# A change to a kernel

A Trainium2 kernel in raw Bass. Each change is traced through the code before it is run; then its result is given, and at the end why.

## The inputs

From the reference program:

~~~python
D_MODEL = 2048
BATCH = 1
SEQ = 256
DEPTH = 2
SSM_GROUP = 16
SSM_STATE = 64
SSM_GROUPS = D_MODEL // SSM_GROUP
HEAD_DIM = 128
N_HEADS = D_MODEL // HEAD_DIM
D_FF = 11 * D_MODEL // 4
CONV_WIDTH = 3
BLOCK_Q = 128
N_A_LAYERS = max(1, DEPTH // 2)
N_B_LAYERS = DEPTH - N_A_LAYERS
N_MOD = 6
NORM_EPS = 1e-6
STEP_MIN = 1e-3
STEP_MAX = 1e-1
FORGET_BIAS_MEAN = 3.0
kernel_name = "yoco_s5_fox_convffn_adaln"
~~~

The reference program's inputs, by name, type and shape:

~~~text
x: float32 [1, 256, 2048]
c: float32 [1, 2048]
mod_w: float32 [2, 2048, 12288]
mod_b: float32 [2, 12288]
norm_mix_g: float32 [2, 2048]
norm_ffn_g: float32 [2, 2048]
ssm_w_in: float32 [1, 2048, 2048]
ssm_log_step: float32 [1, 128]
ssm_a_re: float32 [1, 128, 64]
ssm_a_im: float32 [1, 128, 64]
ssm_b_re: float32 [1, 128, 64, 16]
ssm_b_im: float32 [1, 128, 64, 16]
ssm_c_re: float32 [1, 128, 16, 64]
ssm_c_im: float32 [1, 128, 16, 64]
ssm_d: float32 [1, 128, 16]
ssm_glu_w: float32 [1, 2048, 2048]
ssm_glu_b: float32 [1, 2048]
ssm_w_out: float32 [1, 2048, 2048]
kv_mod_w: float32 [2048, 4096]
kv_mod_b: float32 [4096]
kv_norm_g: float32 [2048]
kv_w: float32 [2048, 4112]
forget_b: float32 [16]
attn_w_q: float32 [1, 2048, 2048]
attn_w_out: float32 [1, 2048, 2048]
ffn_w_up: float32 [2, 2048, 11264]
ffn_conv_w: float32 [2, 3, 11264]
ffn_conv_b: float32 [2, 11264]
ffn_w_down: float32 [2, 5632, 2048]
final_norm_g: float32 [2048]
~~~

## The kernel

This version passes the check below. Parts that the changes do not touch are left out, as marked.

~~~python
from contextlib import ExitStack
import concourse.bass as bass
from concourse import mybir
F32 = mybir.dt.float32
F32R = mybir.dt.float32r
ALU = mybir.AluOpType
ACT = mybir.ActivationFunctionType
AX_X = mybir.AxisListType.X
P = 128
D = 2048
S = 256
KT = D // P
TB = S // P
FF = 11 * D // 4
FT = FF // P
HEADS = 16
GROUPS, STATE, GW = 128, 64, 16
# ... lines 18 to 21 left out
ROUND = 12582912.0
TWO_PI_1 = 6.28125
# ... lines 24 to 30 stand in the diff
GU = KT // UK
DU = FT // UK
SH_M0, SC_M0, G_M0, SH_F0, SC_F0, G_F0, SH_KV, SC_KV, SH_M1, SC_M1, G_M1, SH_F1, SC_F1, G_F1 = range(14)
U_IN = 0
U_GLU = U_IN + 2 * GU
U_OUT = U_GLU + 2 * GU
U_UP0 = U_OUT + 2 * GU
U_DOWN0 = U_UP0 + 11 * GU
U_K = U_DOWN0 + 2 * DU
U_V = U_K + 2 * GU
U_Q = U_V + 2 * GU
U_AO = U_Q + 2 * GU
U_UP1 = U_AO + 2 * GU
U_DOWN1 = U_UP1 + 11 * GU
U_END = U_DOWN1 + 2 * DU
XG = KT
XD0 = XG + 2 * GU + KT
XD1 = XD0 + 2 * DU + 3 * KT
# ... lines 49 to 59 stand in the diff
            emit(i * step, j)
def trunk(nc, x, c, mod_w, mod_b, norm_mix_g, norm_ffn_g, ssm_w_in, ssm_log_step, ssm_a_re, ssm_a_im,
# ... lines 62 to 65 left out
    with ctx:
        top = [16512]
        def sb(name, shape, dt=F32, at=None):
            n = 2 if dt == mybir.dt.bfloat16 else 4
            for d in shape[1:]:
                n *= d
            if at is None:
                at = top[0]
                top[0] += (n + 31) // 32 * 32
# ... lines 75 to 83 stand in the diff
        h = sb("h", [P, 2, KT, S], F32R)
        big_at = top[0]
        big = sb("big", [P, 3, KT, S])
        acc_at = top[0]
        mod_acc = sb("mod_acc", [P, D])
        ones = sb("ones", [P, P])
# ... lines 90 to 96 left out
        cT = sb("cT", [P, KT])
        half_pi = sb("half_pi", [P, 1])
        eps = sb("eps", [P, 1])
        scr_at = top[0]
# ... lines 101 to 103 left out
        def gain(n, kt=None):
            return gains[:, n * KT:(n + 1) * KT] if kt is None else gains[:, n * KT + kt:n * KT + kt + 1]
        u_t = big[:, 0]
# ... lines 107 to 109 left out
        ffg = sb("ffg", [P, 48, S], at=big_at)
# ... lines 111 to 122 left out
        prod = sb("prod", [P, 4, 2, S], at=scr_at)
        yb = sb("yb", [P, 2, S], at=scr_at + 8192)
# ... lines 125 to 130 stand in the diff
        fc = sb("fc", [P, 4, S], at=scr_at + 1536)
        fw_raw = sb("fw_raw", [P, KT, HEADS], at=scr_at + 5632)
# ... lines 133 to 135 left out
        att = sb("att", [P, 4, 384], at=scr_at + 5632)
        att_t = sb("att_t", [P, 2, 384], at=scr_at + 5632 + 6144)
# ... lines 138 to 144 stand in the diff
        x_loaded, nat_loaded, ab_loaded, bc_loaded, fw_loaded = (
            sem("x_loaded"), sem("nat_loaded"), sem("ab_loaded"), sem("bc_loaded"), sem("fw_loaded"))
        consts, silu_done, rest_loaded, b_loaded, c_loaded = (
            sem("consts"), sem("silu_done"), sem("rest_loaded"), sem("b_loaded"), sem("c_loaded"))
        prep_red, gs_done, fc_zero, iota_done, zhi_done, zlo_done, x_out, copied, f_act = (
            sem("prep_red"), sem("gs_done"), sem("fc_zero"), sem("iota_done"), sem("zhi_done"), sem("zlo_done"), sem("x_out"), sem("copied"), sem("f_act"))
        turned, turned_out = sem("turned"), sem("turned_out")
        prep_act, prep_dve, bar_done = sem("prep_act"), sem("prep_dve"), sem("bar_done")
# ... lines 153 to 159 stand in the diff
        s_sg, s_zg = sem("s_sg"), sem("s_zg")
        conv_act, conv_1, conv_2, silu_c, ffg_done = (
            sem("conv_act"), sem("conv_1"), sem("conv_2"), sem("silu_c"), sem("ffg_done"))
        fw_split, f_sum, f_evac, f_turn, f_step, f_cum, sel_done, mask_done = (
            sem(n) for n in ("fw_split", "f_sum", "f_evac", "f_turn", "f_step", "f_cum", "sel_done", "mask_done"))
        a_s, a_masked, a_max, a_neg, a_exp, a_rec, a_p, a_t, a_tc, a_o, a_ohi, a_olo = (
            sem(f"a_{n}") for n in ("s", "masked", "max", "neg", "exp", "rec", "p", "t", "tc", "o", "ohi", "olo"))
        o_scaled, o_turned, o_copied, stored = sem("o_scaled"), sem("o_turned"), sem("o_copied"), sem("stored")
        block = ctx.enter_context(nc.Block())
        def rows(w):
            return w.rearrange("(t p) n -> p t n", p=P)
        w_in_v, glu_v, w_out_v = rows(ssm_w_in[0]), rows(ssm_glu_w[0]), rows(ssm_w_out[0])
# ... lines 172 to 174 left out
        mod_v = [rows(mod_w[0]), rows(kv_mod_w), rows(mod_w[1])]
        def mod_section(s):
            return (0, s) if s < SH_KV else (1, s - SH_KV) if s < SH_M1 else (2, s - SH_M1)
# ... lines 178 to 191 stand in the diff
            def load_pair(wv, col, base, s=None):
                for g in range(2):
                    def one(k, j):
                        load_w(lambda r: wv[:, bass.ds(k * UK + (j * UK + r), 1), col + UC * g:col + UC * (g + 1)], base + GU * g + j, k)
                        if s is not None:
                            load_m(s, GU * g + j, k)
# ... lines 198 to 204 left out
            def load_down(layer, base, sections=None):
                for g in range(2):
                    def one(k, j, m):
                        load_w(lambda r: down_v[layer][:, bass.ds(k * UK + (j * UK + r), 1), UC * g:UC * (g + 1)], base + DU * g + j, k)
                        if m:
                            load_m(sections[g], j, k)
# ... lines 211 to 233 stand in the diff
                load_up(0, i + 1, U_UP0 + 16, i * 16, s=(SH_KV, i))
            with sp.Fori(0, 2) as i:
# ... lines 236 to 251 left out
        N_BATCH = 30
        @block.gpsimd
        def _(pool):
# ... lines 255 to 287 left out
            pool.wait_ge(turned_out, N_BATCH)
            s5(0)
            with pool.Fori(1, 8) as m:
                s5(m)
            def gate(g, base):
                pool.wait_ge(silu_c, g + (base + 1))
                pool.tensor_tensor(ffg[:, bass.ds(g * 4, 4)], conv[:, 0:4], conv[:, 4:8], ALU.mult).then_inc(ffg_done, 1)
            with pool.Fori(0, 11) as g:
                gate(g, 0)
            pool.wait_ge(ffg_done, 11)
            pool.memset(fc[:, :, :], 0.0).then_inc(fc_zero, 1)
# ... lines 299 to 312 left out
        def _(act):
# ... lines 314 to 366 left out
                    turn_out(B_CT + 4 * n + b, c_t[:, n, 4 * b:4 * b + 4].rearrange("p t s -> p (t s)"), scale=(1.0, -1.0)[n])
            for n in range(2):
# ... lines 369 to 382 stand in the diff
                act.wait_ge(mod_ready, shift + 1)
                def one(k, j):
                    act.wait_ge(scaled, k + (KT * n + j + 1))
# ... lines 386 to 399 stand in the diff
                def f(g):
                    act.wait_ge(w_used, base + GU * (g + 1))
                    src = psum[:, 4 * g:4 * g + 4]
                    if len(dst(g).shape) == 4:
# ... lines 404 to 413 stand in the diff
                ge(act, s_prod, m * 8 + 2 * (q - 1))
                act.wait_ge(s_r, m * 4 + (q + 1))
# ... lines 416 to 420 left out
            def s5(m):
# ... lines 422 to 424 left out
                act.activation(u_t[:, bass.ds(m * 2, 2)], yb[:, :], ACT.Gelu_apprx_tanh).then_inc(s_g, 1)
            s5(0)
# ... lines 427 to 439 stand in the diff
                        t = 4 * b + j
                        act.activation(big[:, 1, 8 * g + t], psum[:, 4 * g + t // 2, S * (t % 2):S * (t % 2 + 1)], ACT.Sigmoid,
                                       bias=gain(GLUB, 8 * g + t)).then_inc(s_sg, 1)
                for b in range(2):
# ... lines 444 to 453 stand in the diff
                    act.wait_ge(w_used, g * GU + (up_base + GU))
                    for t in range(8):
                        tile = g * 4 + (t if t < 4 else t - 4 + FT)
                        a = act.activation(conv[:, t], psum[:, bank + t // 2, S * (t % 2):S * (t % 2 + 1)], ACT.Identity,
# ... lines 458 to 492 stand in the diff
            plain_pair(U_K, copy_out(U_K, 2, lambda g: big[:, 0, 8 * g:8 * g + 8].rearrange("p (b t) s -> p b (t s)", b=4)))
            plain_pair(U_V, copy_out(U_V, 4, lambda g: v_nat[:, :, UC * g:UC * g + UC].rearrange("p t (b n) -> p t b n", b=2)))
# ... lines 495 to 502 left out
            def heads(i):
# ... lines 504 to 509 left out
                for e in range(4):
                    act.wait_ge(a_t, i * 4 + (e + 1))
                    ge(act, a_o, i * 4 + (e - 1))
                    act.activation(att_t[:, e % 2], psum[:, 4 + e % 2, 0:384], ACT.Copy).then_inc(a_tc, 1)
# ... lines 514 to 516 left out
            def out_hi(i, e):
                act.wait_ge(a_o, i * 4 + (e + 1))
                act.activation(h[:, 0, bass.ds(i * 4 + e, 1)], psum[:, 6 + e % 2, 0:S].unsqueeze(1), ACT.Copy).then_inc(a_ohi, 1)
# ... lines 520 to 529 stand in the diff
        @block.vector
# ... lines 531 to 548 stand in the diff
                dve.tensor_tensor(modT[:, bass.ds(sdyn + s, 1)], psum[:, bank, 0:KT].unsqueeze(1),
# ... lines 550 to 567 stand in the diff
            mod_add(SH_M0, 1)
            RE, IM, DRE, DIM, MAG, TURN, SIN, COS, K1, K2, FR, FI = range(12)
            seen = [0]
            def pd(ins):
                ins.then_inc(prep_dve, 1)
# ... lines 573 to 623 left out
            for n, (a, b, op) in enumerate(((0, 1, ALU.subtract), (1, 0, ALU.add))):
                if n:
                    dve.wait_ge(bar_done, 4)
                dve.tensor_tensor(b_tmp[:, 0], b_raw[:, a], f_r, ALU.mult).then_inc(bar_done, 1)
                dve.tensor_tensor(b_tmp[:, 1], b_raw[:, b], f_i, ALU.mult).then_inc(bar_done, 1)
# ... lines 629 to 631 left out
                    dve.tensor_tensor(b_bar[r, n, :, g, :], b_tmp[r, 0], b_tmp[r, 1], op).then_inc(bar_done, 1)
                mod_add(SH_M0, 6 + n)
# ... lines 634 to 643 stand in the diff
                if sums is not None:
                    i, bank = sums
# ... lines 646 to 658 left out
                def scale_x(k, j):
                    dve.scalar_tensor_tensor(out=buf[:, bass.ds(k + j, 1)], in0=xT[:, bass.ds(k + j, 1)], scalar=gain_of(k + j),
                                             in1=rstd[:, :].unsqueeze(1), op0=ALU.mult, op1=ALU.mult).then_inc(scaled, 1)
                def rest(k, j):
                    dve.wait_ge(xhi_done, k + (XN[n] + j + 1))
                    dve.scalar_tensor_tensor(out=h[:, 1, bass.ds(k + j, 1)], in0=buf[:, bass.ds(k + j, 1)],
                                             scalar=modT[:, shift, bass.ds(k + j, 1)], in1=h[:, 0, bass.ds(k + j, 1)].bitcast(F32),
                                             op0=ALU.add, op1=ALU.subtract).then_inc(xlo_done, 1)
# ... lines 667 to 686 stand in the diff
                    dve.wait_ge(w_used, base + units * (g + 1))
                    dve.wait_ge(mod_ready, section + 1)
                    for t in range(8):
# ... lines 690 to 700 stand in the diff
                dve.wait_ge(s_v, m * 4 + (q + 1))
# ... lines 702 to 750 left out
            with dve.Fori(1, 8) as m:
                s5(m)
# ... lines 753 to 759 stand in the diff
                    dve.wait_ge(s_sg, t + 4)
                    dve.tensor_tensor(big[:, 1, t:t + 4], big[:, 1, t:t + 4], big[:, 0, t:t + 4], ALU.mult).then_inc(s_zg, 1)
                for b in range(2):
# ... lines 763 to 784 stand in the diff
                norm(n, sq, scale, shift, NF0 + layer, sums)
                def taps(g, bank):
                    for b in range(4):
                        dve.wait_ge(conv_act, g * 4 + (4 * gbase + b + 1))
                        for lag, tap, done in ((1, 1, conv_1), (2, 0, conv_2)):
                            if lag == 2:
                                dve.wait_ge(conv_1, g * 4 + (4 * gbase + b + 1))
                            for t in (2 * b, 2 * b + 1):
                                tile = g * 4 + (t if t < 4 else t - 4 + FT)
                                c0 = S * (t % 2)
                                ins = dve.scalar_tensor_tensor(
                                    out=conv[:, t, lag:], in0=psum[:, bank + b, c0:c0 + S - lag],
                                    scalar=convT[:, layer, tap, bass.ds(tile, 1)], in1=conv[:, t, lag:], op0=ALU.mult, op1=ALU.add)
# ... lines 798 to 836 stand in the diff
            pair(U_K, none, SC_F1)
            pair(U_V, none, G_F1)
            dve.wait_ge(f_sum, 1)
            dve.tensor_copy(f_nat[:, :, :], psum[:, 0, 0:TB * HEADS].rearrange("p (t n) -> p t n", t=TB)).then_inc(f_evac, 1)
            dve.wait_ge(f_turn, 1)
            dve.wait_ge(fc_zero, 1)
            dve.tensor_scalar(fc[0:HEADS, 0], psum[0:HEADS, 1, 0:S], fb[:, :], None, ALU.add).then_inc(f_step, 1)
# ... lines 844 to 855 left out
            def heads(i):
# ... lines 857 to 864 left out
                for e in range(4):
# ... lines 866 to 868 left out
                    for tb, (c0, c1) in enumerate(((0, P), (P, 3 * P))):
                        ins = dve.tensor_scalar(att[:, e, c0:c1], att[:, e, c0:c1], stat[:, 2, e, tb:tb + 1], None, ALU.mult)
                    ins.then_inc(a_p, 1)
                for e in range(4):
                    dve.wait_ge(a_ohi, i * 4 + (e + 1))
                    hd = bass.ds(i * 4 + e, 1)
                    dve.tensor_tensor(h[:, 1, hd], psum[:, 6 + e % 2, 0:S].unsqueeze(1), h[:, 0, hd].bitcast(F32),
                                      ALU.subtract).then_inc(a_olo, 1)
            dve.wait_ge(mask_done, 3)
            heads(0)
# ... lines 879 to 885 stand in the diff
            mm = lambda out, a, b, start=False: pe.matmul(out, a, b, start=start, stop=False, skip_group_check=True)
            def turn(b, blocks, ready=None):
                if ready is not None:
                    pe.wait_ge(*ready)
                ge(pe, turned_out, b - 7)
                c0 = 0
                for src in blocks:
                    n = src.shape[0]
                    ins = pe.transpose(psum[0:src.shape[1], b % 8, c0:c0 + n], src, ident[0:n, 0:n])
                    c0 += n
                ins.then_inc(turned, 1)
            def mod_sum(s, bank, sdyn=0):
                pe.wait_ge(mod_used, sdyn * KT + KT * (s + 1))
                for kt in range(KT):
                    ins = mm(psum[:, bank, kt:kt + 1], mod_acc[:, P * kt:P * (kt + 1)], ones[:, 0:1], kt == 0)
# ... lines 901 to 916 left out
                                            for i in range(4)], (bar_done, 4 * n + 4))
# ... lines 918 to 934 stand in the diff
                        c0 = k * UC + P * t
                        wh, wl = w_hi[:, sl, c0:c0 + P], w_lo[:, sl, c0:c0 + P]
                        acc = psum[:, bank + t // 2, S * (t % 2):S * (t % 2 + 1)]
                        mm(acc, wh, x_hi, first and k == 0 and t % 2 == 0)
# ... lines 939 to 964 stand in the diff
                b = 4 + 2 * (q % 2)
                ge(pe, s_rotm, m * 4 + (q - 1))
                n = m * 2 + q // 2
                for part in range(2):
                    for e in range(2):
                        r = slice(32 * (2 * (q % 2) + e), 32 * (2 * (q % 2) + e) + 32)
                        ins = mm(psum[:, b + e, S * part:S * (part + 1)], b_t[r, part, n], u_t[r, n], part == 0)
                ins.then_inc(s_bu, 1)
            def outputs(m, q):
# ... lines 974 to 976 left out
                for half in range(2):
                    pe.wait_ge(s_prod, m * 8 + (2 * q + half + 1))
                    for e in range(2):
                        r = slice(32 * (2 * (q % 2) + e), 32 * (2 * (q % 2) + e) + 32)
                        for i in range(2):
                            ins = mm(psum[r, q // 2, 0:S], c_t[:, half, n, r], prod[:, 2 * half + i, e],
                                     half == 0 and i == 0)
                    ins.then_inc(s_y, 1)
# ... lines 985 to 990 left out
            pe.wait_ge(copied, 2)
# ... lines 992 to 1009 stand in the diff
                        h_group(up_base + GU * g, 4 * g, dyn=p * 16)
                    if sections:
                        mod_sum(sections[0], 0, p)
# ... lines 1013 to 1030 stand in the diff
                        acc = [psum[:, bank + 2 * tb + e] for e in range(2)]
                        wh, wl = ([w[:, sl, k * UC + 512 * e:k * UC + 512 * (e + 1)] for e in range(2)] for w in (w_hi, w_lo))
# ... lines 1033 to 1036 left out
                        for e in range(2):
                            ins = mm(acc[e], x_lo, wh[e])
# ... lines 1039 to 1058 left out
            def heads(i):
# ... lines 1060 to 1077 left out
                def values(e):
# ... lines 1079 to 1082 left out
                    mm(psum[:, 6 + e % 2, P:S], v_h[1], att_t[:, e % 2, S:3 * P]).then_inc(a_o, 1)
# ... lines 1084 to 1088 left out
            pe.wait_ge(copied, 8)
            pe.wait_ge(sel_done, 2)
# ... lines 1091 to 1099 stand in the diff
                for j in range(4):
                    ins = pe.transpose(psum[:, b % 4, P * j:P * (j + 1)], big[:, 0, 4 * (b % 4) + j, P * (b // 4):P * (b // 4 + 1)],
                                       ident[:, :])
                ins.then_inc(o_turned, 1)
# ... lines 1104 to 1122 left out
~~~

## The check

Each version is built for the chip and then run in the instruction-level simulator with its race detector on. The run must end, and the outputs must be finite and agree with the reference within bounds. A version can fail by a data race, a semaphore race, a deadlock, NaN or inf, wrong values, a read of memory that it has not written, or a refusal by the build. The simulator fills memory that was never written with NaN and refuses most reads of bytes that still belong to an earlier tile.

## Change 1, to the kernel above

~~~diff
--- before.py
+++ after.py
@@ -24,7 +24,7 @@
 TWO_PI_2 = 0.0019340515136718750
 TWO_PI_3 = 2 * PI - TWO_PI_1 - TWO_PI_2
 MASKED = -1.0e30
-NRAW, NSPLIT, NMOD = 4, 2, 2
+NW, NMOD, LEAD = 4, 2, 3
 UK = 2
 UC = 1024
 WF = UK * UC
@@ -49,11 +49,15 @@
 XN = (0, XG + 2 * GU, XD0 + 2 * DU, XD0 + 2 * DU + KT, XD0 + 2 * DU + 2 * KT)
 BANK_DOWN = (0, 4)
 PREP_DVE = 22
+FIRST = 2 * KT
 def flat(ap):
     return ap.rearrange("p a n -> p (a n)")
 def ge(eng, sem, value):
     if not (isinstance(value, int) and value <= 0):
         eng.wait_ge(sem, value)
+def ring(slots, i):
+    t = (12 if slots == 2 else 0) + 2 * (i % slots)
+    return slice(t, t + 2)
 def steps(eng, n, step, emit):
     with eng.Fori(0, n // step) as i:
         for j in range(step):
@@ -75,9 +79,11 @@
             return nc.alloc_sbuf_tensor_at(name, shape, dt, offset=at)
         def sem(name):
             return ctx.enter_context(nc.semaphore(name))
-        w_raw = sb("w_raw", [P, NRAW, WF])
-        w_hi = sb("w_hi", [P, NSPLIT, WF], F32R)
-        w_lo = sb("w_lo", [P, NSPLIT, WF], F32R)
+        raw_at = top[0]
+        w_raw = sb("w_raw", [P, NW, WF])
+        w_lo = sb("w_lo", [P, NW, WF], F32R, at=raw_at)
+        w_hi = sb("w_hi", [P, NW, WF], F32R)
+        first = sb("first", [P, NW, 2, D], at=raw_at)
         m_raw = sb("m_raw", [P, NMOD, D])
         xT = sb("xT", [P, KT, S])
         h_at = top[0]
@@ -125,6 +131,7 @@
         arg = sb("arg", [P, 2, 2, S], at=scr_at + 10240)
         prm = sb("prm", [P, 4, ST], at=scr_at + 14336)
         iota = sb("iota", [P, S], at=scr_at + 15360)
+        sqb = sb("sqb", [P, 8, S], at=scr_at + 8192)
         conv = sb("conv", [P, 8, S], at=scr_at)
         sel = sb("sel", [P, HEADS, P], at=acc_at)
         mask = sb("mask", [P, 384], at=scr_at)
@@ -138,7 +145,7 @@
         stat = sb("stat", [P, 3, 4, TB], at=scr_at + 5632 + 6144 + 3072)
         fb = sb("fb", [HEADS, 1], at=scr_at + 5632 + 6144 + 3072 + 96)
         psum = ctx.enter_context(nc.psum_tensor("psum_all", [P, 8, 512], F32))
-        w_full = [sem(f"w_full{i}") for i in range(NRAW)]
+        w_full = [sem(f"w_full{i}") for i in range(NW)]
         m_full = [sem(f"m_full{i}") for i in range(NMOD)]
         hi_done, lo_done, w_used = sem("hi_done"), sem("lo_done"), sem("w_used")
         mod_used, acc_ready, sum_ready, mod_ready = sem("mod_used"), sem("acc_ready"), sem("sum_ready"), sem("mod_ready")
@@ -153,7 +160,8 @@
         c_zero = sem("c_zero")
         sq_done, ss_done, r_done, scaled, xhi_done, xlo_done = (
             sem("sq_done"), sem("ss_done"), sem("r_done"), sem("scaled"), sem("xhi_done"), sem("xlo_done"))
-        evac = sem("evac")
+        ss_half = sem("ss_half")
+        first_full = [sem(f"first_full{i}") for i in range(NW)]
         s_v, s_k, s_r, s_abs, s_tab, s_bu = (sem(n) for n in ("s_v", "s_k", "s_r", "s_abs", "s_tab", "s_bu"))
         s_rotm, s_rota, s_z, s_prod, s_y, s_yd, s_g = (
             sem(n) for n in ("s_rotm", "s_rota", "s_z", "s_prod", "s_y", "s_yd", "s_g"))
@@ -178,14 +186,16 @@
         @block.sync
         def _(sp):
             def load_w(src, st, dyn=0):
-                if st >= NRAW:
-                    sp.wait_ge(lo_done, dyn + (st - NRAW + 1))
+                if st < NW:
+                    sp.wait_ge(mod_used, FIRST - 2 * (NW - 1 - st // 2))
+                else:
+                    sp.wait_ge(w_used, dyn + (st - NW + 1))
                 for k in range(UK):
-                    sp.dma_start(w_raw[:, st % NRAW, UC * k:UC * (k + 1)], src(k)).then_inc(w_full[st % NRAW], 16)
+                    sp.dma_start(w_raw[:, st % NW, UC * k:UC * (k + 1)], src(k)).then_inc(w_full[st % NW], 16)
             def load_m(s, kt, dyn=0, sdyn=0):
                 t, ms = mod_section(s)
                 st = KT * s + kt
-                if st >= NMOD:
+                if not (isinstance(sdyn, int) and isinstance(dyn, int)) or st >= FIRST + NMOD:
                     sp.wait_ge(mod_used, sdyn * KT + dyn + (st - NMOD + 1))
                 src = mod_v[t][:, bass.ds(dyn + kt, 1), bass.ds(sdyn * D + ms * D, D)]
                 sp.dma_start(m_raw[:, st % NMOD], src).then_inc(m_full[st % NMOD], 16)
@@ -211,23 +221,23 @@
                     steps(sp, KT, 4, lambda k, j: one(k, j, sections is not None))
                     for j in range(KT, DU):
                         one(0, j, False)
-            for kt in range(NMOD):
-                load_m(SH_M0, kt)
-            steps(sp, KT - NMOD, 2, lambda k, j: load_m(SH_M0, NMOD + j, k))
-            steps(sp, KT, 2, lambda k, j: load_m(SC_M0, j, k))
+            for n in range(FIRST // 2):
+                s, kt = n // (KT // 2), 2 * n % KT
+                ge(sp, mod_used, 2 * (n - NW + 1))
+                sp.dma_start(first[:, n % NW],
+                             mod_v[0][:, kt:kt + 2, D * s:D * (s + 1)]).then_inc(first_full[n % NW], 16)
             for j in range(2 * GU):
                 k, g = j % GU, j // GU
                 load_w(lambda r: w_in_v[:, UK * k + r, UC * g:UC * g + UC], U_IN + j)
-            for j in range(NRAW):
+            for j in range(NW):
                 load_w(lambda r: glu_v[:, UK * j + r, 0:UC], U_GLU + j)
-            steps(sp, KT, 2, lambda k, j: load_m(G_M0, j, k))
-            for j in range(NRAW, GU):
-                load_w(lambda r: glu_v[:, UK * j + r, 0:UC], U_GLU + j)
-            def glu_half(k, j):
-                load_w(lambda r: glu_v[:, bass.ds(k * UK + (j * UK + r), 1), UC:2 * UC], U_GLU + GU + j, k)
-                for e in range(2):
-                    load_m(SH_F0, 2 * j + e, k * 2)
-            steps(sp, GU, 4, glu_half)
+            for j in range(NMOD):
+                load_m(G_M0, j)
+            steps(sp, KT - NMOD, 2, lambda k, j: load_m(G_M0, NMOD + j, k))
+            for j in range(2 * GU):
+                if j >= NW:
+                    load_w(lambda r: glu_v[:, UK * (j % GU) + r, UC * (j // GU):UC * (j // GU + 1)], U_GLU + j)
+                load_m(SH_F0, j)
             load_pair(w_out_v, 0, U_OUT, SC_F0)
             load_up(0, 0, U_UP0, 0, s=(G_F0, 0))
             with sp.Fori(0, 2) as i:
@@ -369,14 +379,17 @@
                 for b in range(4):
                     turn_out(B_BT + 4 * n + b, b_t[:, n, 4 * b:4 * b + 4].rearrange("p t s -> p (t s)"))
             def hi(st, dyn=0):
-                act.wait_ge(w_full[st % NRAW], dyn * (16 * UK // NRAW) + 16 * UK * (st // NRAW + 1))
-                ge(act, w_used, dyn + (st - NSPLIT + 1))
-                act.activation(w_hi[:, st % NSPLIT], w_raw[:, st % NRAW], ACT.Copy).then_inc(hi_done, 1)
-            def squares(buf, ready):
-                act.wait_ge(*ready)
+                act.wait_ge(w_full[st % NW], dyn * (16 * UK // NW) + 16 * UK * (st // NW + 1))
+                if st < NW:
+                    act.wait_ge(mod_used, FIRST - 2 * (1 - st // 2))
+                act.activation(w_hi[:, st % NW], w_raw[:, st % NW], ACT.Copy).then_inc(hi_done, 1)
+            def squares(i, g):
+                if g:
+                    act.wait_ge(ss_half, i)
                 for b in range(4):
-                    act.activation(buf[:, 4 * b:4 * b + 4], xT[:, 4 * b:4 * b + 4], ACT.Square).then_inc(sq_done, 1)
-            def root(i, bank=7):
+                    act.wait_ge(x_out, KT * (i - 1) + 8 * g + 2 * b + 2)
+                    act.activation(sqb[:, 2 * b:2 * b + 2], xT[:, 8 * g + 2 * b:8 * g + 2 * b + 2], ACT.Square).then_inc(sq_done, 1)
+            def root(i, bank):
                 act.wait_ge(ss_done, i + 1)
                 act.activation(rstd[:, :], psum[:, bank, 0:S], ACT.Sqrt, scale=1.0 / D, bias=eps[:, :]).then_inc(r_done, 1)
             def norm_hi(buf, shift, n):
@@ -386,14 +399,14 @@
                     act.activation(h[:, 0, bass.ds(k + j, 1)], buf[:, bass.ds(k + j, 1)], ACT.Identity,
                                    bias=modT[:, shift, bass.ds(k + j, 1)]).then_inc(xhi_done, 1)
                 steps(act, KT, 4, one)
-            def ring_hi(src, unit0, i, k=0, t0=None):
-                ge(act, w_used, k + (unit0 + i - 1))
+            def ring_hi(src, unit0, i, slots, k=0, t0=None):
+                ge(act, w_used, k + (unit0 + i - slots + 1))
                 t = 2 * i if t0 is None else t0
-                act.activation(h[:, 0, 12 + 2 * (i % 2):14 + 2 * (i % 2)], src[:, bass.ds(k * 2 + t, 2)], ACT.Copy).then_inc(xhi_done, 1)
+                act.activation(h[:, 0, ring(slots, i)], src[:, bass.ds(k * 2 + t, 2)], ACT.Copy).then_inc(xhi_done, 1)
             def plain_pair(base, evac_out=None):
                 for g in range(2):
                     for j in range(GU):
-                        hi(base + GU * g + j + 2)
+                        hi(base + GU * g + j + LEAD)
                     if evac_out is not None:
                         evac_out(g)
             def copy_out(base, count, dst, scale=1.0):
@@ -404,10 +417,12 @@
                         src = src.rearrange("p (t b) n -> p t b n", t=TB)
                     act.activation(dst(g), src, ACT.Copy, scale=scale).then_inc(copied, 1)
                 return f
-            squares(big[:, 0], (turned_out, N_BATCH))
-            hi(U_IN)
-            hi(U_IN + 1)
-            root(0)
+            act.wait_ge(turned_out, N_BATCH)
+            for b in range(8):
+                act.activation(big[:, 0, 2 * b:2 * b + 2], xT[:, 2 * b:2 * b + 2], ACT.Square).then_inc(sq_done, 1)
+            for j in range(LEAD):
+                hi(U_IN + j)
+            root(0, 7)
             norm_hi(big[:, 0], SH_M0, 0)
             plain_pair(U_IN, copy_out(U_IN, 0, lambda g: u_t[:, 8 * g:8 * g + 8].rearrange("p (b t) s -> p b (t s)", b=4)))
             def tables(m, q):
@@ -427,13 +442,13 @@
             with act.Fori(1, 8) as m:
                 s5(m)
             for i in range(2):
-                ring_hi(u_t, U_GLU, i)
+                ring_hi(u_t, U_GLU, i, 2)
             for g in range(2):
                 for j in range(GU):
                     i = GU * g + j + 2
-                    hi(U_GLU + i)
+                    hi(U_GLU + i + LEAD - 2)
                     if i < 2 * GU:
-                        ring_hi(u_t, U_GLU, i, t0=2 * (i % GU))
+                        ring_hi(u_t, U_GLU, i, 2, t0=2 * (i % GU))
                 act.wait_ge(w_used, U_GLU + GU * (g + 1))
                 for b in range(2):
                     for j in range(4):
@@ -444,10 +459,9 @@
                     act.wait_ge(s_zg, 2 * g + b + 1)
                     t = 8 * g + 4 * b
                     act.activation(h[:, 0, t:t + 4], big[:, 1, t:t + 4], ACT.Copy).then_inc(zhi_done, 1)
-            plain_pair(U_OUT)
-            def ffn(layer, n, buf, sq, shift, up_base, down_base, gbase, ready):
-                squares(sq, ready)
-                root(1 if n == 1 else 3)
+            plain_pair(U_OUT, lambda g: squares(1, g))
+            def ffn(layer, n, sq, shift, up_base, down_base, gbase, n_sum):
+                root(n_sum - 1, 3)
                 norm_hi(sq, shift, n)
                 def taps(g, bank):
                     ge(act, ffg_done, g + gbase)
@@ -458,35 +472,35 @@
                                            scale=convT[:, layer, 2, bass.ds(tile, 1)], bias=convT[:, layer, 3, bass.ds(tile, 1)])
                         if t % 2:
                             a.then_inc(conv_act, 1)
-                    act.wait_ge(conv_2, g * 4 + (4 * gbase + 4))
+                    act.wait_ge(conv_2, g * 4 + (4 * gbase + 2))
                     act.activation(conv[:, 0:4], conv[:, 0:4], ACT.Silu).then_inc(silu_c, 1)
                 with act.Fori(0, 5) as p:
                     for g in range(2):
                         for j in range(GU):
-                            hi(up_base + GU * g + j + 2, p * 16)
+                            hi(up_base + GU * g + j + LEAD, p * 16)
                         taps(p * 2 + g, 4 * g)
-                for j in range(GU):
-                    hi(up_base + 10 * GU + j + 2)
+                for j in range(GU - LEAD):
+                    hi(up_base + 10 * GU + j + LEAD)
+                act.wait_ge(ffg_done, gbase + 2)
+                for i in range(LEAD):
+                    hi(down_base + i)
+                    ring_hi(ffg, down_base, i, 4)
                 taps(10, 0)
                 act.wait_ge(ffg_done, gbase + 11)
-                for i in range(2):
-                    ring_hi(ffg, down_base, i)
+                def down(i, k=0):
+                    if down_base + i < U_END:
+                        hi(down_base + i, k)
+                    if i < 2 * DU:
+                        ring_hi(ffg, down_base, i, 4, k, t0=2 * (i % DU))
                 for g in range(2):
-                    def one(k, j):
-                        i = DU * g + 2 + j
-                        hi(down_base + i, k)
-                        ring_hi(ffg, down_base, i, k, t0=4 + 2 * j)
-                    steps(act, DU - 2, 4, one)
-                    for i in (DU * (g + 1), DU * (g + 1) + 1):
-                        if down_base + i < U_END:
-                            hi(down_base + i)
-                        if g == 0:
-                            ring_hi(ffg, down_base, i, t0=2 * (i - DU))
-            ffn(0, 1, None, big[:, 2], SH_F0, U_UP0, U_DOWN0, 0, (x_out, 2))
-            squares(big[:, 0], (x_out, 4))
+                    steps(act, 16, 4, lambda k, j: down(DU * g + LEAD + j, k))
+                    for j in range(16 + LEAD, DU + LEAD):
+                        down(DU * g + j)
+                    squares(n_sum, g)
+            ffn(0, 1, big[:, 2], SH_F0, U_UP0, U_DOWN0, 0, 2)
             act.dma_start(fw_raw[:, :, :], kv_v[:, :, 2 * D:2 * D + HEADS]).then_inc(fw_loaded, 16)
             act.dma_start(fb[:, :], forget_b.rearrange("(h a) -> h a", a=1)).then_inc(fw_loaded, 16)
-            root(2)
+            root(2, 7)
             norm_hi(big[:, 0], SH_KV, 2)
             act.wait_ge(fw_loaded, 32)
             act.activation(fw_hi[:, :, :], fw_raw[:, :, :], ACT.Copy).then_inc(fw_split, 1)
@@ -520,10 +534,9 @@
             heads(0)
             with act.Fori(1, 4) as i:
                 heads(i)
-            plain_pair(U_AO)
-            ffn(1, 4, None, big[:, 2], SH_F1, U_UP1, U_DOWN1, 11, (x_out, 6))
-            squares(big[:, 0], (x_out, 8))
-            root(4)
+            plain_pair(U_AO, lambda g: squares(3, g))
+            ffn(1, 4, big[:, 2], SH_F1, U_UP1, U_DOWN1, 11, 4)
+            root(4, 7)
             for b in range(8):
                 act.wait_ge(o_turned, b + 1)
                 act.activation(out_nat[:, b // 4, 512 * (b % 4):512 * (b % 4 + 1)], psum[:, b % 4, :], ACT.Copy).then_inc(o_copied, 1)
@@ -531,18 +544,23 @@
         def _(dve):
             def lo(st, dyn=0):
                 dve.wait_ge(hi_done, dyn + (st + 1))
-                ge(dve, w_used, dyn + (st - NSPLIT + 1))
-                dve.tensor_tensor(w_lo[:, st % NSPLIT], w_raw[:, st % NRAW], w_hi[:, st % NSPLIT].bitcast(F32),
+                dve.tensor_tensor(w_lo[:, st % NW], w_raw[:, st % NW], w_hi[:, st % NW].bitcast(F32),
                                   ALU.subtract).then_inc(lo_done, 1)
             def mod_add(s, kt, dyn=0, sdyn=0):
                 st = KT * s + kt
-                dve.wait_ge(m_full[st % NMOD], sdyn * 128 + dyn * 8 + 16 * (st // NMOD + 1))
+                if s < 2:
+                    n = st // 2
+                    dve.wait_ge(first_full[n % NW], dyn * 2 + 16 * (n // NW + 1))
+                    block = first[:, n % NW, kt % 2]
+                else:
+                    dve.wait_ge(m_full[st % NMOD], sdyn * 128 + dyn * 8 + 16 * ((st - FIRST) // NMOD + 1))
+                    block = m_raw[:, st % NMOD]
                 if isinstance(dyn, int) and kt == 0:
                     ge(dve, sum_ready, sdyn + s)
-                    dve.tensor_scalar(mod_acc[:, :], m_raw[:, 0], cT[:, 0:1], None, ALU.mult).then_inc(mod_used, 1)
+                    dve.tensor_scalar(mod_acc[:, :], block, cT[:, 0:1], None, ALU.mult).then_inc(mod_used, 1)
                     return
                 dve.wait_ge(mod_used, sdyn * KT + dyn + st)
-                dve.scalar_tensor_tensor(out=mod_acc[:, :], in0=m_raw[:, st % NMOD], scalar=cT[:, bass.ds(dyn + kt, 1)],
+                dve.scalar_tensor_tensor(out=mod_acc[:, :], in0=block, scalar=cT[:, bass.ds(dyn + kt, 1)],
                                          in1=mod_acc[:, :], op0=ALU.mult, op1=ALU.add).then_inc(mod_used, 1)
             def mod_out(s, bank, sdyn=0):
                 dve.wait_ge(sum_ready, sdyn + (s + 1))
@@ -550,18 +568,18 @@
                                   mod_bias[:, bass.ds(sdyn * KT + s * KT, KT)].unsqueeze(1), ALU.add).then_inc(mod_ready, 1)
             def pair(base, evac, s=None, dyn=0, sdyn=0):
                 if s is not None:
-                    mod_add(s, 0, 0, sdyn)
-                    mod_add(s, 1, 0, sdyn)
-                for j in range(2, 2 * GU):
+                    for j in range(LEAD):
+                        mod_add(s, j, 0, sdyn)
+                for j in range(LEAD, 2 * GU):
                     lo(base + j, dyn)
-                    if j == GU + 1:
+                    if j == GU + LEAD - 1:
                         evac(0)
                     if s is not None:
                         mod_add(s, j, 0, sdyn)
-                lo(base + 2 * GU, dyn)
+                for j in range(LEAD):
+                    lo(base + 2 * GU + j, dyn)
                 if s is not None:
                     mod_out(s, 0, sdyn)
-                lo(base + 2 * GU + 1, dyn)
                 evac(1)
             dve.wait_ge(turned_out, B_C + 1)
             mod_add(SH_M0, 0)
@@ -634,10 +652,10 @@
             dve.wait_ge(consts, 5)
             dve.tensor_tensor_scan(out=iota[:, :], data0=iota[:, :], data1=iota[:, :], initial=0.0, op0=ALU.mult,
                                    op1=ALU.add).then_inc(iota_done, 1)
-            steps(dve, KT // 2, 2, lambda k, j: mod_add(SH_M0, KT // 2 + j, k))
-            mod_add(SC_M0, 0)
-            mod_add(SC_M0, 1)
-            steps(dve, KT - 2, 2, lambda k, j: mod_add(SC_M0, 2 + j, k))
+            for kt in range(KT // 2, KT):
+                mod_add(SH_M0, kt)
+            for kt in range(KT):
+                mod_add(SC_M0, kt)
             mod_out(SH_M0, 0)
             mod_out(SC_M0, 1)
             def norm(n, buf, scale, shift, g, sums=None, free=None):
@@ -667,20 +685,19 @@
                 if scale is None:
                     steps(dve, KT, 4, scale_x)
                     return
-                for j in range(4):
+                for j in range(2):
                     scale_x(0, j)
-                with dve.Fori(0, 3) as i:
-                    for j in range(4):
-                        scale_x(i * 4, j + 4)
-                    for j in range(4):
-                        rest(i * 4, j)
-                for j in range(4):
-                    rest(12, j)
-            def ring_lo(src, i, count, unit0, k=0, t0=None):
+                with dve.Fori(0, KT // 2 - 1) as i:
+                    for j in range(2):
+                        scale_x(i * 2, j + 2)
+                    for j in range(2):
+                        rest(i * 2, j)
+                for j in range(2):
+                    rest(KT - 2, j)
+            def ring_lo(src, i, count, slots, k=0, t0=None):
                 dve.wait_ge(xhi_done, k + (count + i + 1))
-                ge(dve, w_used, k + (unit0 + i - 1))
                 t = 2 * i if t0 is None else t0
-                r = slice(12 + 2 * (i % 2), 14 + 2 * (i % 2))
+                r = ring(slots, i)
                 dve.tensor_tensor(h[:, 1, r], src[:, bass.ds(k * 2 + t, 2)], h[:, 0, r].bitcast(F32), ALU.subtract).then_inc(xlo_done, 1)
             def add_to_x(base, units, section, banks=(0, 4)):
                 def f(g):
@@ -690,11 +707,11 @@
                         ins = dve.scalar_tensor_tensor(out=xT[:, 8 * g + t], in0=psum[:, banks[g] + t // 2, S * (t % 2):S * (t % 2 + 1)],
                                                        scalar=modT[:, section, 8 * g + t:8 * g + t + 1], in1=xT[:, 8 * g + t],
                                                        op0=ALU.mult, op1=ALU.add)
-                    ins.then_inc(x_out, 1)
+                        ins.then_inc(x_out, 1)
                 return f
             none = lambda g: None
-            lo(U_IN)
-            lo(U_IN + 1)
+            for j in range(LEAD):
+                lo(U_IN + j)
             norm(0, big[:, 0], SC_M0, SH_M0, NM0, (0, 7))
             pair(U_IN, none)
             def round_arg(m, q):
@@ -753,7 +770,7 @@
             for i in range(2):
                 if i == 0:
                     dve.wait_ge(s_g, 8)
-                ring_lo(u_t, i, XG, U_GLU)
+                ring_lo(u_t, i, XG, 2)
             def sigmoid_gate(g):
                 for b in range(2):
                     t = 8 * g + 4 * b
@@ -763,22 +780,18 @@
                     t = 8 * g + 4 * b
                     dve.wait_ge(zhi_done, 2 * g + b + 1)
                     dve.tensor_tensor(h[:, 1, t:t + 4], big[:, 1, t:t + 4], h[:, 0, t:t + 4].bitcast(F32), ALU.subtract).then_inc(zlo_done, 1)
-            for j in range(2, GU + 2):
+            mod_out(G_M0, 4)
+            for j in range(LEAD):
+                mod_add(SH_F0, j)
+            for j in range(LEAD, 2 * GU + LEAD):
                 lo(U_GLU + j)
-                ring_lo(u_t, j, XG, U_GLU, t0=2 * (j % GU))
-                if j == GU:
-                    mod_out(G_M0, 0 + 4)
-            sigmoid_gate(0)
-            for j in range(GU + 2, 2 * GU):
-                for e in range(2):
-                    mod_add(SH_F0, 2 * (j - GU - 2) + e)
-                lo(U_GLU + j)
-                ring_lo(u_t, j, XG, U_GLU, t0=2 * (j % GU))
-            for e in range(4):
-                mod_add(SH_F0, 2 * (GU - 2) + e)
-            lo(U_OUT)
+                if j - 1 < 2 * GU:
+                    ring_lo(u_t, j - 1, XG, 2, t0=2 * ((j - 1) % GU))
+                if j == GU + LEAD - 1:
+                    sigmoid_gate(0)
+                if j < 2 * GU:
+                    mod_add(SH_F0, j)
             mod_out(SH_F0, 0)
-            lo(U_OUT + 1)
             sigmoid_gate(1)
             pair(U_OUT, add_to_x(U_OUT, GU, G_M0), SC_F0)
             def ffn(layer, n, sq, scale, shift, gate_s, sums, up_base, down_base, gbase, count, sections):
@@ -798,39 +811,36 @@
                             ins.then_inc(done, 1)
                 with dve.Fori(0, 5) as p:
                     pair(up_base, lambda g: taps(p * 2 + g, 4 * g), G_F0 if sections else None, p * 16, p)
-                for j in range(2, GU + 2):
+                for j in range(LEAD, GU):
                     lo(up_base + 10 * GU + j)
+                for i in range(LEAD):
+                    lo(down_base + i)
+                    ring_lo(ffg, i, count, 4)
                 taps(10, 0)
-                dve.wait_ge(ffg_done, gbase + 11)
-                for i in range(2):
-                    ring_lo(ffg, i, count, down_base)
                 out = add_to_x(down_base, DU, gate_s, (4, 0))
                 for g in range(2):
                     s = sections[g] if sections else None
-                    def one(k, j, with_m):
-                        i = DU * g + 2 + j
-                        lo(down_base + i, k)
-                        ring_lo(ffg, i, count, down_base, k, t0=4 + 2 * j)
-                        if with_m:
-                            mod_add(s, 2 + j, k)
+                    def down(i, k=0, block=None):
+                        if down_base + i < U_END:
+                            lo(down_base + i, k)
+                        if i < 2 * DU:
+                            ring_lo(ffg, i, count, 4, k, t0=2 * (i % DU))
+                        if block is not None:
+                            mod_add(s, block, k)
+                    if s is None:
+                        steps(dve, 16, 4, lambda k, j: down(DU * g + LEAD + j, k))
+                    else:
+                        for j in range(LEAD):
+                            mod_add(s, j)
+                        steps(dve, 12, 4, lambda k, j: down(DU * g + LEAD + j, k, LEAD + j))
+                        for j in range(12 + LEAD, 16 + LEAD):
+                            down(DU * g + j, 0, j if j < KT else None)
+                    for j in range(16 + LEAD, DU + LEAD):
+                        down(DU * g + j)
                     if s is not None:
-                        mod_add(s, 0)
-                        mod_add(s, 1)
-                        steps(dve, 12, 4, lambda k, j: one(k, j, True))
-                        for j in range(12, DU - 2):
-                            one(0, j, j < KT - 2)
-                    else:
-                        steps(dve, DU - 2, 4, lambda k, j: one(k, j, False))
-                    for e in range(2):
-                        i = DU * (g + 1) + e
-                        if e and s is not None:
-                            mod_out(s, BANK_DOWN[g])
-                        if down_base + i < U_END:
-                            lo(down_base + i)
-                        if g == 0:
-                            ring_lo(ffg, i, count, down_base, t0=2 * (i - DU))
+                        mod_out(s, BANK_DOWN[g])
                     out(g)
-            ffn(0, 1, big[:, 2], SC_F0, SH_F0, G_F0, (1, 7), U_UP0, U_DOWN0, 0, XD0, (G_M1, SH_F1))
+            ffn(0, 1, big[:, 2], SC_F0, SH_F0, G_F0, (1, 3), U_UP0, U_DOWN0, 0, XD0, (G_M1, SH_F1))
             norm(2, big[:, 0], SC_KV, SH_KV, NKV, (2, 7))
             dve.wait_ge(fw_split, 1)
             dve.tensor_tensor(fw_lo[:, :, :], fw_raw[:, :, :], fw_hi[:, :, :].bitcast(F32), ALU.subtract).then_inc(fw_split, 1)
@@ -879,7 +889,7 @@
             with dve.Fori(1, 4) as i:
                 heads(i)
             pair(U_AO, add_to_x(U_AO, GU, G_M1))
-            ffn(1, 4, big[:, 2], SC_F1, SH_F1, G_F1, (3, 7), U_UP1, U_DOWN1, 11, XD1, None)
+            ffn(1, 4, big[:, 2], SC_F1, SH_F1, G_F1, (3, 3), U_UP1, U_DOWN1, 11, XD1, None)
             norm(5, big[:, 0], None, None, NFIN, (4, 7))
         @block.tensor
         def _(pe):
@@ -918,17 +928,17 @@
             pe.wait_ge(turned_out, N_BATCH)
             mod_sum(SH_M0, 0)
             mod_sum(SC_M0, 1)
-            def sums(i, buf, bank):
-                for kt in range(KT):
-                    if kt % 4 == 0:
-                        pe.wait_ge(sq_done, 4 * i + kt // 4 + 1)
-                    ins = mm(psum[:, bank, 0:S], ones[:, :], buf[:, kt], kt == 0)
-                ins.then_inc(ss_done, 1)
+            def sums(i, g, buf, bank):
+                for kt in range(8):
+                    if kt % 2 == 0:
+                        pe.wait_ge(sq_done, 8 * i + 4 * g + kt // 2 + 1)
+                    ins = mm(psum[:, bank, 0:S], ones[:, :], buf[:, kt], g == 0 and kt == 0)
+                ins.then_inc(ss_done if g else ss_half, 1)
             def unit(st, dyn, bank, xt, x_ready, first=False):
                 pe.wait_ge(lo_done, dyn + (st + 1))
                 for sem_, value in x_ready:
                     pe.wait_ge(sem_, value)
-                sl = st % NSPLIT
+                sl = st % NW
                 for k in range(UK):
                     x_hi, x_lo = xt(k)
                     for t in range(8):
@@ -939,26 +949,32 @@
                         mm(acc, wh, x_lo)
                         ins = mm(acc, wl, x_hi)
                 ins.then_inc(w_used, 1)
-            def group(base, n, bank, xt, ready, dyn=0):
+            def group(base, n, bank, xt, ready, dyn=0, n_sum=None):
                 def one(k, j, first=False):
                     unit(base + j, dyn + k, bank, lambda r: xt(k, j, r), ready(k, j), first)
-                one(0, 0, True)
-                one(0, 1)
-                with pe.Fori(0, n // 2 - 1) as i:
-                    for j in range(2):
-                        one(i * 2, 2 + j)
-            def h_group(base, bank, dyn=0, made=None):
+                for j in range(NW):
+                    one(0, j, j == 0)
+                if n_sum is not None:
+                    sums(*n_sum)
+                if n >= 3 * NW:
+                    with pe.Fori(0, n // NW - 1) as i:
+                        for j in range(NW):
+                            one(i * NW, NW + j)
+                for j in range(n // NW * NW if n >= 3 * NW else NW, n):
+                    one(0, j)
+            def h_group(base, bank, dyn=0, made=None, n_sum=None):
                 group(base, GU, bank, lambda k, j, r: [flat(h[:, n, bass.ds(k * UK + (j * UK + r), 1)]) for n in range(2)],
-                      lambda k, j: [(made[0], k * UK + (made[1] + UK * (j + 1)))] if made else [], dyn)
-            def h_pair(base, made=None):
+                      lambda k, j: [(made[0], k * UK + (made[1] + UK * (j + 1)))] if made else [], dyn, n_sum)
+            def h_pair(base, made=None, n_sum=None):
                 h_group(base, 0, made=made)
-                h_group(base + GU, 4)
-            def ring_group(stage, first_unit, n, bank, count):
+                h_group(base + GU, 4, n_sum=n_sum)
+            def ring_group(stage, first_unit, n, bank, count, slots, n_sum=None):
                 def tiles(k, j, r):
-                    t = 12 + 2 * ((first_unit + j) % 2) + r
+                    t = ring(slots, first_unit + j).start + r
                     return h[:, 0, t], h[:, 1, t]
-                group(stage + first_unit, n, bank, tiles, lambda k, j: [(xlo_done, k + (count + first_unit + j + 1))])
-            sums(0, big[:, 0], 7)
+                group(stage + first_unit, n, bank, tiles, lambda k, j: [(xlo_done, k + (count + first_unit + j + 1))], n_sum=n_sum)
+            for g in range(2):
+                sums(0, g, big[:, 0, 8 * g:8 * g + 8], 7)
             pe.wait_ge(mod_ready, 2)
             h_pair(U_IN, (xlo_done, XN[0]))
             def inputs(m, q):
@@ -992,18 +1008,18 @@
             for m in range(8):
                 s5(m)
             pe.wait_ge(s_yd, 16)
-            ring_group(U_GLU, 0, GU, 0, XG)
             mod_sum(G_M0, 4)
+            ring_group(U_GLU, 0, GU, 0, XG, 2)
             pe.wait_ge(mod_ready, G_M0 + 1)
-            ring_group(U_GLU, GU, GU, 4, XG)
+            ring_group(U_GLU, GU, GU, 4, XG, 2)
             mod_sum(SH_F0, 0)
             pe.wait_ge(mod_ready, SH_F0 + 1)
             pe.wait_ge(zlo_done, 4)
-            h_pair(U_OUT)
+            h_pair(U_OUT, n_sum=(1, 0, sqb, 3))
+            sums(1, 1, sqb, 3)
             mod_sum(SC_F0, 0)
             pe.wait_ge(mod_ready, SC_F0 + 1)
-            def ffn(i, sq, up_base, down_base, x0, count, sections):
-                sums(i, sq, 7)
+            def ffn(n_sum, up_base, down_base, x0, count, sections):
                 pe.wait_ge(xlo_done, x0 + KT)
                 with pe.Fori(0, 5) as p:
                     for g in range(2):
@@ -1013,18 +1029,18 @@
                         pe.wait_ge(mod_ready, p + (sections[0] + 1))
                 h_group(up_base + 10 * GU, 0)
                 for g in range(2):
-                    ring_group(down_base, DU * g, DU, 4 * (1 - g), count)
+                    ring_group(down_base, DU * g, DU, 4 * (1 - g), count, 4, (n_sum, 0, sqb, 7) if g else None)
                     if sections:
                         mod_sum(sections[1 + g], BANK_DOWN[g])
                         pe.wait_ge(mod_ready, sections[1 + g] + 1)
-            ffn(1, big[:, 2], U_UP0, U_DOWN0, XN[1], XD0, (G_F0, G_M1, SH_F1))
-            sums(2, big[:, 0], 7)
+                sums(n_sum, 1, sqb, 7)
+            ffn(2, U_UP0, U_DOWN0, XN[1], XD0, (G_F0, G_M1, SH_F1))
             h_pair(U_K, (xlo_done, XN[2]))
             mod_sum(SC_F1, 0)
             pe.wait_ge(mod_ready, SC_F1 + 1)
             def v_unit(st, bank, kt, first=False):
                 pe.wait_ge(lo_done, st + 1)
-                sl = st % NSPLIT
+                sl = st % NW
                 for k in range(UK):
                     for tb in range(TB):
                         x_hi, x_lo = (h[:, n, kt + k, P * tb:P * (tb + 1)] for n in range(2))
@@ -1091,9 +1107,9 @@
             pe.wait_ge(f_cum, 1)
             for i in range(4):
                 heads(i)
-            h_pair(U_AO, (a_olo, 0))
-            ffn(3, big[:, 2], U_UP1, U_DOWN1, XN[4], XD1, None)
-            sums(4, big[:, 0], 7)
+            h_pair(U_AO, (a_olo, 0), (3, 0, sqb, 3))
+            sums(3, 1, sqb, 3)
+            ffn(4, U_UP1, U_DOWN1, XN[4], XD1, None)
             pe.wait_ge(scaled, 6 * KT)
             for b in range(8):
                 ge(pe, o_copied, b - 3)
~~~

### Trace

1. Hunks in order.
 - Constants: four weight slots, LEAD 3; new `FIRST`, `ring`.
 - `w_lo` laid over `w_raw`, `w_hi` has four slots, `first` lies over both; new `sqb` at `scr_at + 8192`.
 - Semaphores: `evac` goes, `ss_half` and `first_full` come.
 - SP: `load_w` waits on `w_used`; sections 0 and 1 load through `first`; the GLU and G_M0 order changes.
 - ACT: `hi`, `squares` in halves, `root` bank, ring of 2 or 4 slots, lookahead 3, `conv_2` count.
 - DVE: `lo` in place, `mod_add`, `pair`, `norm` steps of 2, `x_out` per tile, GLU loop, `down`.
 - PE: `sums` in halves, `group` with `n_sum`, `mod_sum(G_M0, 4)` earlier, `sums(1, 1, sqb, 3)` before `mod_sum(SC_F0, 0)`.

2. Space. `WF` is 2048 fp32, 8192 bytes. Old: 4+2+2 slots, 65536 bytes. New: 4 raw plus 4 hi, 65536 bytes. `first` is 4·2·2048·4 = 65536 bytes, exactly that span. No growth.

3. `first` against weights. Blocks n%4 = 0, 1 lie on raw slots 0-1, 2-3; n%4 = 2, 3 on hi slots 0-1, 2-3. `load_w` for st 0,1 waits `mod_used` 26, and the last block there is n = 12 (adds 24, 25). St 2,3 waits 28 (n = 13). `hi` st 0,1 waits 30 (n = 14), st 2,3 waits 32. Reload n = 4 waits 2, after adds 0 and 1. The `first_full` count, 16·(n//4+1), fits. Closed.

4. In-place `lo`. It reads `w_raw[:, st % NW]` and writes the same addresses element for element. ACT's read precedes it by `hi_done`; PE reads after `lo_done`. Refill of unit st waits `w_used` st-3, so unit st-4 is finished, and `hi(st)` waits for that refill. `w_full` gains 32 per fill, and dyn·8 is 32 per four units. Closed.

5. `m_raw`: st 32 and 33 are first fills; st 34 waits `mod_used` 33. `m_full` counts from `FIRST`: st 32 gives 16, st 34 gives 32. Closed.

6. GLU lookahead. Can DVE stall SP? DVE does `mod_add(SH_F0, 0..2)` and then `lo(19)`. SP's `load_m(SH_F0, 3)` needs `mod_used` 50, which add 1 supplies, before `load_w(20)`. ACT's j loop gives `hi(19..26)` and rings 2..9; DVE gives the same before `sigmoid_gate(0)`. Ring slot reuse i = 9 waits `w_used` 24, and DVE is covered through `xhi_done`. `mod_sum(G_M0, 4)` uses bank 4 after `s_yd` 16. The G_M0 adds are in left-out lines. The visible part closes.

7. Half sums against PSUM. `sums(1, 0, sqb, 3)` restarts bank 3; may DVE still be in `add_to_x(0)` at t = 6, 7, which reads bank 3? PE first runs units U_OUT+8..11. Unit U_OUT+11 needs `lo(U_OUT+11)`, which DVE issues after `evac(0)` at j = GU+LEAD-1 = 10. VectorE is strict FIFO, and those `x_out` updates come before that `lo_done`. Closed. The down path closes likewise: `lo(down_base+DU+3)` follows `out(0)`.

8. `ss_half` wait. `squares(1, 1)` waits `ss_half` 1, which `sums(0, 0, ...)` already supplied. Could it overwrite `sqb` before `sums(1, 0)` reads it? It also waits `x_out` 10, from `evac(1)`, which waits `w_used` U_OUT+16. PE issues `sums(1, 0)` before the last units of that group, and the TensorE page has matmuls completing in program order. Closed.

9. The end of the U_OUT stage, traced on three engines.
 - PE: after `h_pair(U_OUT, n_sum=(1, 0, sqb, 3))` comes `sums(1, 1, sqb, 3)`, then `mod_sum(SC_F0, 0)`. The first `pe.wait_ge` of `sums` asks `sq_done` 8·1+4·1+0+1 = 13.
 - ACT: norm 0 gives 8 increments of `sq_done`, `squares(1, 0)` gives four more: 12. The 13th is b = 0 of `squares(1, 1)`, behind `act.wait_ge(x_out, KT * (i - 1) + 8 * g + 2 * b + 2)` = 10.
 - DVE: `pair(U_OUT, add_to_x(...), SC_F0)` raises `x_out` to 8 in `evac(0)`. Its tail is three `lo`, then `mod_out(s, 0, sdyn)`, then `evac(1)`. Counts 9 and 10 come only from `evac(1)`.
 - `mod_out(SC_F0, 0)` begins `dve.wait_ge(sum_ready, sdyn + (s + 1))`; SC_F0 is 4, so 5.

10. Who raises `sum_ready` to 5? One increment per section is the numbering: `mod_add` for section s waits s, `mod_out` waits s+1. The producer is `mod_sum`, whose increment falls on the left-out line after its matmuls; `mod_out` reads the bank those matmuls write. Sections 0 to 3 give 4, and the fifth is `mod_sum(SC_F0, 0)`, still behind `sums(1, 1)` on PE.
 So PE waits for ACT's 13th square, ACT waits for DVE's `evac(1)`, and DVE waits in `mod_out` for PE. Could a queue skip ahead? A later PE matmul cannot pass the waiting one: the reorder window only pulls LDWEIGHTS, and DVE is strict FIFO. In the old order `sums(1, ...)` came inside `ffn`, after `mod_sum(SC_F0, 0)`, so the cycle is new. It holds on every schedule.

11. Same place elsewhere. U_AO has no section, so `evac(1)` is not blocked. In the down stage `mod_sum(sections[1 + g], ...)` sits inside the loop and `sums(n_sum, 1, sqb, 7)` after it, so `mod_out` is fed before `out(1)`. No cycle there.

12. `sqb` aliases. It spans `scr_at` 8192..16384. `fb` is at 5632+6144+3072+96 = 14944, inside tile 6. After `ffn(0, ...)`, which ends in `squares(2, 1)`, ACT issues `act.dma_start(fb[:, :], ...)` with no wait for the square's write or PE's read of tile 6. Before, the squares went to `big[:, 0]`. This is an unordered write, but it comes after the first feed-forward, beyond step 9.

13. Other places: `ring(4, i)` uses h tiles 0..7; i = 0 waits `w_used` `down_base - 3`, so tiles 0..9 of the last up group are read. In `pair`, `lo` of the next three units needs only `load_m` 0 and 1 of the next section, whose slots adds 14 and 15 freed. Closed, the body of `load_up` being left out.

14. Weighing. The U_OUT cycle of step 9 is met first and on every schedule; the `fb` race of step 12 lies behind it and is not reached. The forecast is a hang of PE, ACT and DVE at the end of the SSM output projection.

Verdict before the run: it deadlocks (chance of passing: 3 in 100).

### Result

The version deadlocked.

~~~text
DeadlockException: Deadlock detected!
simulate(): machine quiescent with 47 timeline(s) still parked — deadlock:
  core 0 I-11816: parked on SemWait { wait: SyncWait { sync_type: semaphore, id: 138, ant_name: Some("sq_done"), wait_mode: sem_ge_imm, wait_value: Some(13), wait_reg: None }, receive_overhead_ns: 29 }
  core 0 I-20041: parked on SemWait { wait: SyncWait { sync_type: semaphore, id: 167, ant_name: Some("silu_c"), wait_mode: sem_ge_reg, wait_value: None, wait_reg: Some("Pool_tmp_3169") }, receive_overhead_ns: 8 }
  core 0 I-3690: parked on SemWait { wait: SyncWait { sync_type: semaphore, id: 129, ant_name: Some("x_out"), wait_mode: sem_ge_imm, wait_value: Some(10), wait_reg: None }, receive_overhead_ns: 8 }
[cut]
~~~

## Trying a fix

Step 9 found it: `sq_done` 13 is PE's wait in `sums(1, 1, sqb, 3)`, `x_out` 10 is ACT's in `squares(1, 1)`; `silu_c` is Pool waiting downstream. The list is cut. `mod_sum(SC_F0, 0)` must precede that half sum. Step 12's `fb` load and Pool's `gate` also need ordering.

~~~diff
--- before.py
+++ after.py
@@ -302,4 +302,5 @@
             def gate(g, base):
                 pool.wait_ge(silu_c, g + (base + 1))
+                pool.wait_ge(conv_2, g * 4 + (4 * base + 4))
                 pool.tensor_tensor(ffg[:, bass.ds(g * 4, 4)], conv[:, 0:4], conv[:, 4:8], ALU.mult).then_inc(ffg_done, 1)
             with pool.Fori(0, 11) as g:
@@ -500,6 +501,6 @@
             ffn(0, 1, big[:, 2], SH_F0, U_UP0, U_DOWN0, 0, 2)
             act.dma_start(fw_raw[:, :, :], kv_v[:, :, 2 * D:2 * D + HEADS]).then_inc(fw_loaded, 16)
+            root(2, 7)
             act.dma_start(fb[:, :], forget_b.rearrange("(h a) -> h a", a=1)).then_inc(fw_loaded, 16)
-            root(2, 7)
             norm_hi(big[:, 0], SH_KV, 2)
             act.wait_ge(fw_loaded, 32)
@@ -1017,7 +1018,7 @@
             pe.wait_ge(zlo_done, 4)
             h_pair(U_OUT, n_sum=(1, 0, sqb, 3))
-            sums(1, 1, sqb, 3)
             mod_sum(SC_F0, 0)
             pe.wait_ge(mod_ready, SC_F0 + 1)
+            sums(1, 1, sqb, 3)
             def ffn(n_sum, up_base, down_base, x0, count, sections):
                 pe.wait_ge(xlo_done, x0 + KT)
~~~

`mod_sum` uses bank 0, already evacuated, so bank 3's half sum survives; `mod_out` then frees `evac(1)`. Two hidden races close too: `root(2, 7)` orders PE's reads of `sqb` before the `fb` load, and Pool regains the wait for `conv[:, 4:8]` that `conv_2` +2 took from `silu_c`. `base` likely equals `gbase` in both layers. The main risk is a later fault in left-out lines. Chance of passing: 72 in 100.

The patched version passed the check.

The run bears out the cycle: of the three hunks only the one on PE can end the hang, since the others add a wait and put a load later. DVE's wait for `sum_ready` is not among the printed messages. The patch was not run on a chip. The `fb` and `gate` hunks were not tested alone, so neither race is proven by a run, and `base` for layer 1 rests on left-out lines. The `fb` load gives up its overlap with the last half sum. The early SiLU stays. The half sum also stands behind the wait for `mod_ready`, which the cure does not need; that orders nothing new, since `mod_out` stands before `evac(1)` on DVE.

## Why change 1 failed

The deciding rule is that PE, ACT and DVE each meet their waits in queue order, so an engine must not wait for work that hangs on an increment which its own queue issues later. Before the change, the whole sum stood behind `mod_sum(SC_F0, 0)`, and that order kept `mod_out` fed. A chip would hang too: each missing increment stands behind another of these waits, and the Trainium skill's page on hangs names unsatisfiable semaphore waits as a cause.

The trace in hindsight. The forecast was right, and steps 9 and 10 decided it. Step 10 rested on a left-out line for the `sum_ready` increment, step 6 on the left-out G_M0 adds, and step 13 on the left-out body of `load_up`. Step 12's `fb` write was never reached in the failing run; in the patched version `root(2, 7)`, with its wait for `ss_done` 3, precedes that load.

One omission: step 1 lists the `conv_2` count, but no step tests it. ACT now waits for 2 of 4, while `gate` reads `conv[:, 4:8]` after `silu_c` alone. The failing run stopped before any `gate`; the patched version adds a `conv_2` wait there.

To carry over. When work that waits is moved earlier on an engine's in-order queue, follow its wait back through every producer, and check that none of them needs an increment which the same queue issues later.
